# A change to a kernel

A Trainium2 kernel in raw Bass. Each change is traced through the code before it is run; then its result is given, and at the end why.

## The inputs

From the reference program:

~~~python
D_MODEL = 1024
BATCH = 1
SEQ = 128
DEPTH = 1
DEC_BATCH = 1
DEC_SEQ = 512
PAST_LEN = 128
GRID_W = 64
HG_HEADS = 4
HG_DK = 128
HG_DV = 128
HG_CHUNK = 64
DA_HEADS = 4
DA_DQK = 64
DA_DV = 2 * DA_DQK
Q_BLOCK = 128
N_EXPERTS = 16
EC_CAPACITY = 2
D_FF_EXPERT = 1024
ROPE_BASE = 10000.0
EPS = 1e-6
HG_W = HG_HEADS * HG_DK
HG_WV = HG_HEADS * HG_DV
DA_WQK = DA_HEADS * 2 * DA_DQK
DA_WV = DA_HEADS * DA_DV
SPLIT_SIZES = (HG_W, HG_W, HG_W, HG_WV, HG_WV, DA_WQK, DA_WQK, DA_WV, 2 * D_MODEL)
N_IN = sum(SPLIT_SIZES)
kernel_name = 'hybrid_hgrn2_diffattn_ec_moe_diffusion_step'
_drawn_inputs = setup_inputs
def setup_inputs(seed: int = 0) -> dict:
    key = jax.random.key(seed)
    ks = jax.random.split(key, 26)
    def nrm(k, shape, s):
        return jax.random.normal(k, shape, jnp.float32) * s
    D = D_MODEL
    return {
        'x_prompt': nrm(ks[0], (BATCH, SEQ, D), 1.0),
        'x_sample': nrm(ks[1], (DEC_BATCH, DEC_SEQ, D), 1.0),
        'cache_k': nrm(ks[2], (DEC_BATCH, DEPTH, PAST_LEN, DA_HEADS, 2, DA_DQK), 1.0),
        'cache_v': nrm(ks[3], (DEC_BATCH, DEPTH, PAST_LEN, DA_HEADS, DA_DV), 1.0),
        'state_hgrn': nrm(ks[4], (DEC_BATCH, DEPTH, 2, HG_HEADS, HG_DK, HG_DV), 0.5),
        'c': nrm(ks[5], (DEC_BATCH, D), 1.0),
        'c_ctx': nrm(ks[6], (D,), 1.0),
        'norm1_w': 1.0 + nrm(ks[7], (DEPTH, D), 0.02),
        'norm2_w': 1.0 + nrm(ks[8], (DEPTH, D), 0.02),
        'w_mod': nrm(ks[9], (DEPTH, D, 6 * D), 0.5 * D ** -0.5),
        'b_mod': nrm(ks[10], (DEPTH, 6 * D), 0.02),
        'w_in': nrm(ks[11], (DEPTH, D, N_IN), D ** -0.5),
        'b_gate': nrm(ks[12], (DEPTH, 2 * D), 0.02),
        'hgrn_lb_logits': nrm(ks[13], (2, DEPTH + 1, HG_W), 0.1),
        'hgrn_norm_w': 1.0 + nrm(ks[14], (DEPTH, HG_HEADS, HG_DV), 0.02),
        'qk_norm_w': 1.0 + nrm(ks[15], (DEPTH, 2, DA_DQK), 0.02),
        'diff_lambda': nrm(ks[16], (DEPTH, 4, DA_DQK), 0.1),
        'diff_subln_w': 1.0 + nrm(ks[17], (DEPTH, DA_DV), 0.02),
        'w_branch_hgrn': nrm(ks[18], (DEPTH, HG_WV, D), HG_WV ** -0.5),
        'w_branch_attn': nrm(ks[19], (DEPTH, DA_WV, D), DA_WV ** -0.5),
        'w_out': nrm(ks[20], (DEPTH, D, D), D ** -0.5),
        'router_w': nrm(ks[21], (DEPTH, D, N_EXPERTS), D ** -0.5),
        'w_exp_gate': nrm(ks[22], (DEPTH, N_EXPERTS, D, D_FF_EXPERT), D ** -0.5),
        'w_exp_up': nrm(ks[23], (DEPTH, N_EXPERTS, D, D_FF_EXPERT), D ** -0.5),
        'w_exp_down': nrm(ks[24], (DEPTH, N_EXPERTS, D_FF_EXPERT, D), D_FF_EXPERT ** -0.5),
    }
def setup_inputs(seed=0):
    import zlib
    import numpy as np
    out = dict(_drawn_inputs(seed))
    spreads = {}
    factors = {'cache_k': 3.467,
     'cache_v': 2.863,
     'state_hgrn': 8.0,
     'norm1_w': 3.01,
     'norm2_w': 8.0,
     'b_gate': 8.0,
     'hgrn_norm_w': 8.0,
     'qk_norm_w': 2.776,
     'diff_lambda': 7.664,
     'diff_subln_w': 25.076}
    for name, (base, spread) in spreads.items():
        noise = np.random.default_rng([zlib.crc32(name.encode()), seed]).standard_normal(out[name].shape)
        drawn = base * np.exp(spread * noise) if base else spread * noise
        out[name] = jnp.asarray(drawn.astype(out[name].dtype))
    for name, factor in factors.items():
        out[name] = (out[name] * factor).astype(out[name].dtype)
    return out
~~~

## The kernel

This version passes the check below. Parts that the changes do not touch are left out, as marked.

~~~python
from contextlib import ExitStack
import concourse.bass as bass
from concourse import mybir
F32 = mybir.dt.float32
F32R = mybir.dt.float32r
U32 = mybir.dt.uint32
U8 = mybir.dt.uint8
I32 = mybir.dt.int32
ALU = mybir.AluOpType
ACT = mybir.ActivationFunctionType
AX_X = mybir.AxisListType.X
P = 128
D = 1024
KD = D // P
NCTX, NLAT, NPAST = 128, 512, 128
T = NCTX + NLAT
NT = T // P
H = 4
DQK = 64
NE = 16
CAP_LAT, CAP_CTX = 2 * NLAT // NE, 2 * NCTX // NE
CAP = CAP_LAT + CAP_CTX
EPS = 1e-6
SCALE = DQK ** -0.5
LAM_INIT = 0.2
LEVELS = 7
C_HQ, C_FF, C_FB, C_HI, C_HG, C_DQ, C_DK, C_DV, C_GL = (512 * i for i in range(9))
TOK = [C_DQ, C_DK, C_DV, C_HI, C_HG]
K_ID, K_MASK, K_RESET, K_SEL, K_COS, K_SIN = 0, 128, 128 + 14 * 64, 1664, 2048, 2304
K_N = K_SIN + 256
M8 = 14 * 64 // 4
K_COLS = 245
def fused_step(nc, A, outs):
    y_prompt, y_sample, new_k, new_v, new_state = outs
    xn_rows = nc.dram_tensor("xn_rows", (T, D), F32, kind="Internal").ap()
    y_rows = nc.dram_tensor("y_rows", (T, D), F32, kind="Internal").ap()
    gl_raw = nc.dram_tensor("gl_raw", (16, P, T), F32, kind="Internal").ap()
    w_in, w_mod = A["w_in"][0], A["w_mod"][0]
    x_tile = [A["x_prompt"][0]] + [A["x_sample"][0, i * P:(i + 1) * P, :] for i in range(4)]
    with ExitStack() as ctx:
        def sem(name):
            return ctx.enter_context(nc.semaphore(name))
        N_ARENA = 30680
        arena = ctx.enter_context(nc.sbuf_tensor("arena", [P, N_ARENA], F32))[:, :]
        top = [0]
        def take(n):
            a = arena[:, top[0]:top[0] + n]
            top[0] += n
            assert top[0] <= N_ARENA, (top[0], N_ARENA)
            return a
        NRAW = 3
        raw = [take(2048) for _ in range(NRAW)]
        o_x = top[0]
        X = take(12544)
# ... lines 55 to 70 left out
        def late(k, n):
            return rest[:, k - K_RESET:k - K_RESET + n]
# ... lines 73 to 77 left out
        def col(n):
            at[0] += n
            return cols[:, at[0] - n:at[0]]
# ... lines 81 to 112 left out
        def part(base, n):
            return X[:, base:base + n]
# ... lines 115 to 130 left out
        QB = part(11264, 1280).rearrange("p (d t) -> p d t", d=2)
# ... lines 132 to 136 left out
        E = [part(4480, 1280).rearrange("p (d t) -> p d t", d=2), part(5760, 1280).rearrange("p (d t) -> p d t", d=2)]
        KS = [part(b, 1280).rearrange("p (d t) -> p d t", d=2) for b in (7040, 11264)]
        QC = [part(b, 640).rearrange("p (d t) -> p d t", d=2) for b in (8320, 10624)]
        attn = part(8960, 640)
        SC = part(9600, 768).rearrange("p (d j e) -> p d j e", d=2, j=3)
        SO = part(10368, 256).rearrange("p (d e) -> p d e", d=2)
# ... lines 143 to 174 left out
        NRE = 6
# ... lines 176 to 179 left out
        NHL = 3
        Wh = [ctx.enter_context(nc.sbuf_tensor(f"w_hi{s}", [P, 2048], F32R))[:, :] for s in range(NHL)]
        Wl = [ctx.enter_context(nc.sbuf_tensor(f"w_lo{s}", [P, 2048], F32R))[:, :] for s in range(NHL)]
        act_hi = ctx.enter_context(nc.sbuf_tensor("act_hi", [P, KD, T], F32R))[:, :, :]
        act_lo = ctx.enter_context(nc.sbuf_tensor("act_lo", [P, KD, T], F32R))[:, :, :]
        brow = arena[:, o_vso + 2048:o_vso + 2560]
        yq = [v_hg, arena[:, o_vso + 2560:o_vso + 5120].rearrange("p (i n) -> p i n", i=NT)]
        kctx = yq[1][:, 0, :]
        xh, xl = (w[:, 0, :].rearrange("p (k t) -> p k t", k=KD) for w in (act_hi, act_lo))
        ah, al = (w[:, 1, :].rearrange("p (k t) -> p k t", k=KD) for w in (act_hi, act_lo))
        PS = ctx.enter_context(nc.psum_tensor("ps", [P, 4096], F32))[:, :]
        def pair(n):
            return PS[:, 1024 * n:1024 * n + 1024]
        def bank(b):
            return PS[:, 512 * b:512 * b + 512]
        xpsum = pair(3).rearrange("p (k t) -> p k t", k=KD)[:, :, 0:CAP]
        def as2(a):
            return a.rearrange("p (b t) -> p b t", b=2)[:, :, 0:320]
        def halves(a):
            return a.rearrange("p (b t) -> p b t", b=2)
        full = [sem(f"psum_full{n}") for n in range(4)]
        free = [sem(f"psum_free{n}") for n in range(4)]
        ledger = [0] * 4
        USE = {}
        def use(key, pr, units=2, beside=0):
            assert key not in USE
            USE[key] = (pr, ledger[pr] - beside, ledger[pr] + units, units)
            ledger[pr] += units
        PIECES, RAWNO, SPLITNO, RELEASE = [], {}, {}, {}
        def piece(key, srcs, split=True):
            RAWNO[key] = len(PIECES)
            if split:
                SPLITNO[key] = len(SPLITNO)
            PIECES.append((key, srcs, split))
        def rows(w, c0, n, k0, k):
            return w[k0 * P:(k0 + k) * P, c0:c0 + n].rearrange("(k p) n -> p k n", p=P)
        def mod_pieces(j):
            for s in range(2):
                piece(("mod", j, s), [(0, 512, 4, rows(w_mod, 512 * j, 512, 4 * s, 4))], split=False)
        ITER = [(h, i) for h in range(H) for i in range(NT)]
        NI = len(ITER)
        STEPS = []
        for j in range(4):
            mod_pieces(j)
            STEPS.append(("mod", j))
        for i in range(NT):
            STEPS.append(("xT", i))
        STEPS.append(("split",))
        def gl_piece(c):
            piece(("gl", c), [(0, 256, 8, rows(w_in, C_GL + 256 * c, 256, 0, 8))])
        def head_pieces(h):
            piece(("f", h), [(0, 128, 8, rows(w_in, C_FF + 128 * h, 128, 0, 8)), (1024, 128, 8, rows(w_in, C_FB + 128 * h, 128, 0, 8))])
            piece(("q", h), [(0, 128, 8, rows(w_in, C_HQ + 128 * h, 128, 0, 8))])
        def br_piece(b, n):
            w = A[("w_branch_hgrn", "w_branch_attn")[b]][0]
            piece(("br", b, n), [(0, 512, 4, rows(w, 512 * n, 512, 0, 4))])
        def out_piece(n, s):
            piece(("out", n, s), [(0, 512, 4, rows(A["w_out"][0], 512 * n, 512, 4 * s, 4))])
        def split(*key):
            STEPS.append(("sp", key))
        for g in range(5):
            for s in range(2):
                piece(("tok", g, s), [(0, 512, 4, rows(w_in, TOK[g], 512, 4 * s, 4))])
        for c in range(5):
            gl_piece(c)
        head_pieces(0)
        head_pieces(1)
        gl_piece(5)
        head_pieces(2)
        mod_pieces(6)
        gl_piece(6)
        head_pieces(3)
        mod_pieces(7)
        gl_piece(7)
        br_piece(0, 0)
        br_piece(1, 0)
        mod_pieces(8)
        br_piece(0, 1)
        mod_pieces(9)
        mod_pieces(4)
        br_piece(1, 1)
        mod_pieces(5)
        for n in range(2):
            for s in range(2):
                out_piece(n, s)
        order = [k for k, _, sp in PIECES if sp]
        for key in order[0:2]:
            split(*key)
        for n in range(10):
            g, s = n // 2, n % 2
            split(*order[n + 2])
            STEPS.append(("tok", g, s))
            if s == 0 and g in (1, 2):
                STEPS.append(("qkT", g - 1))
        def half(k, pr):
            STEPS.append(("gl", k // 2, k % 2, pr))
        def drain(k):
            STEPS.append(("glv", k // 2, k % 2))
        at_da = {2: ("gl", 2), 6: ("gl", 3), 10: ("gl", 4), 14: ("f", 0), 18: ("q", 0)}
        STEPS.append(("da", -1))
        for n in range(NI + 2):
            STEPS.append(("da", n))
            if 1 <= n - 1 <= 20:
                drain(n - 2)
            if n in at_da:
                split(*at_da[n])
            if 1 <= n <= 20:
                half(n - 1, 3)
        def projections(h):
            return [("pf", h, 0, 0), ("pf", h, 0, 1), ("pf", h, 1, 0), ("pf", h, 1, 1), ("pq", h, 0), ("pq", h, 1)]
        split("f", 1)
        STEPS += projections(0)[0:2] + [("f", 0, 0)] + projections(0)[2:4] + [("f", 0, 1)]
        split("q", 1)
        STEPS += projections(0)[4:6]
        STEPS += [("fa", 0, 0), ("fa", 0, 1), ("q", 0)]
        split("gl", 5)
        STEPS += [("pre", 0), ("diag", 0)]
        LEVEL_SPLITS = {(0, 4): ("f", 2), (0, 6): ("q", 2), (1, 0): ("gl", 6), (1, 4): ("f", 3), (1, 6): ("q", 3), (2, 0): ("gl", 7),
                        (2, 4): ("br", 0, 0), (2, 6): ("br", 1, 0), (3, 0): ("br", 0, 1)}
        for h in range(H):
            todo = projections(h + 1) if h + 1 < H else []
            k0 = 20 + 4 * h
            for lv in range(LEVELS):
                if (h, lv) in LEVEL_SPLITS:
                    split(*LEVEL_SPLITS[h, lv])
                STEPS.append(("lev", h, lv))
                if todo:
                    STEPS.append(todo.pop(0))
                if h + 1 < H and lv in (3, 5):
                    STEPS.append(("f", h + 1, lv // 2 - 1))
                if h + 1 < H and lv in (4, 6):
                    STEPS.append(("fa", h + 1, lv // 2 - 2))
                if lv == 0:
                    if h:
                        STEPS.append(("sq", h - 1))
                        drain(k0 - 1)
                        STEPS.append(("oT", h - 1))
                    STEPS.append(("dattn", h))
            if h + 1 < H:
                half(k0, 1)
            STEPS.append(("prep", h))
            if h + 1 < H:
                drain(k0)
                STEPS.append(("q", h + 1))
            STEPS.append(("mod", 6 + h))
            if h + 1 < H:
                half(k0 + 1, 1)
                drain(k0 + 1)
            STEPS.append(("states", h))
            if h + 1 < H:
                half(k0 + 2, 1)
                drain(k0 + 2)
            STEPS.append(("o", h))
            if h + 1 < H:
                STEPS += [("pre", h + 1), ("diag", h + 1)]
                half(k0 + 3, 0)
            else:
                STEPS += [("mod", 4), ("sq", h), ("oT", h)]
        LATE = [4, 5, 10, 11]
        for c in range(8):
            STEPS.append(("mrg", c))
            if c == 3:
                split("br", 1, 1)
                split("out", 0, 0)
                STEPS.append(("mod", 5))
        for n in range(2):
            for s in range(2):
                if (n, s) == (0, 0):
                    split("out", 0, 1)
                    split("out", 1, 0)
                if (n, s) == (0, 1):
                    split("out", 1, 1)
                STEPS.append(("out", n, s))
        for i in range(NT + 1):
            STEPS.append(("h2T", i))
        for j in LATE[2:]:
            mod_pieces(j)
            STEPS.append(("mod", j))
        STEPS.append(("top",))
        def modpair(j):
            return 3 if 6 <= j < 10 else 2
        for st in STEPS:
# ... lines 362 to 373 left out
            elif k == "xT":
                use(("xT", st[1]), 3)
            elif k in ("tok", "out") and st[2] == 0:
                for i in range(NT):
                    use((k, st[1], i), i // 2, 1, i % 2)
# ... lines 379 to 381 left out
            elif k == "da":
# ... lines 383 to 386 left out
                if 0 <= n < NI:
                    use(("AT", n), 2)
            elif k == "pf" and st[3] == 0:
                use(("f", st[1], st[2]), st[2])
            elif k == "pq" and st[2] == 0:
                use(("q", st[1]), 0)
            elif k == "diag":
# ... lines 394 to 399 left out
            elif k == "states":
# ... lines 401 to 404 left out
                use(("U", h, 1), 2, 1, 1)
            elif k == "gl":
                pr = st[3]
                if pr == 3:
                    use(("gl", st[1], st[2]), pr)
                else:
                    use(("gl", st[1], st[2]), pr, 1, 1)
            elif k == "mrg":
                c = st[1]
# ... lines 414 to 423 left out
        def filled(eng, key):
            eng.wait_ge(full[USE[key][0]], USE[key][2])
        def release(ins, key):
            return ins.then_inc(free[USE[key][0]], USE[key][3])
        def begin(pe, key):
            if USE[key][1]:
                pe.wait_ge(free[USE[key][0]], USE[key][1])
        def wrote(ins, key):
            return ins.then_inc(full[USE[key][0]], USE[key][3])
# ... lines 433 to 469 left out
        count = [0] * NRAW
        for n, (key, srcs, split) in enumerate(PIECES):
            count[n % NRAW] += 16 * len(srcs)
            rawfill[key] = count[n % NRAW]
        modno = {}
        for key, srcs, split in PIECES:
            if not split:
                modno[key] = len(modno) + 1
        used, nw, nr = {}, 0, 0
        for key, _, _ in PIECES:
            k = key[0]
            if k == "mod":
# ... lines 482 to 494 left out
            elif k == "q":
                used[key] = (full[0], USE[key][2])
            elif k == "gl":
                pr, _, made, _ = USE["gl", 2 * key[1] + 1, 1]
                used[key] = (full[pr], made)
            elif k == "br":
                c = 4 * key[2] + 3
                used[key] = (full[USE[("my", c)][0]], USE[("my", c)][2])
        def landed(eng, key):
            eng.wait_ge(s_raw[RAWNO[key] % NRAW], rawfill[key])
        def rawv(key):
            return raw[RAWNO[key] % NRAW]
        def hl(key):
            s = SPLITNO[key] % NHL
            return Wh[s], Wl[s]
        SPLITS = [k for k, _, sp in PIECES if sp]
        assert [st[1] for st in STEPS if st[0] == "sp"] == SPLITS
        def gl_bank(c, b):
            pr = USE["gl", c, b][0]
            return bank(7) if pr == 3 else bank(2 * pr + b)
        oaT = pair(2)[:, 640:640 + P]
        def oa_made(eng, n):
            if n + 2 < NI:
                filled(eng, ("AT", n + 2))
            else:
                eng.wait_ge(s_oaT, n + 3 - NI)
        def width(key):
            return 1024 if key[0] == "q" else 2048
        block = ctx.enter_context(nc.Block())
        @block.sync
        def _(sp):
            small = [
                (ident, A["const"][:, K_ID:K_ID + 128]),
                (rest, A["const"][:, K_RESET:K_N]),
                (cols, A["cols"]),
                (mask32, A["const"][:, K_MASK:K_RESET]),
                (lamv, A["diff_lambda"][0].partition_broadcast(P)),
                (ckT.rearrange("p h t -> p (h t)"), A["ckT"]),
                (cv, A["cache_v"][0, 0].rearrange("t h d -> t (h d)")),
            ]
            for dst, src in small[0:3]:
                sp.dma_start(dst, src).then_inc(s_small, 16)
            def load(n):
                key, srcs, split = PIECES[n]
                if n >= NRAW:
                    old = PIECES[n - NRAW][0]
                    if old in SPLITNO:
                        sp.wait_ge(s_lo, SPLITNO[old] + 1)
                    else:
                        sp.wait_ge(*used[old])
                for off, cols, k, src in srcs:
                    dst = raw[n % NRAW][:, off:off + cols * k].rearrange("p (k n) -> p k n", k=k)
                    sp.dma_start(dst, src).then_inc(s_raw[n % NRAW], 16)
            def load_x(i):
                if i >= 2:
                    filled(sp, ("xT", i - 2))
                sp.dma_start(xt[i % 2], x_tile[i]).then_inc(s_x[i % 2], 16)
            def load_brow(j):
                sp.dma_start((brow11 if j == 11 else brow)[0:1, :], A["b_mod"][0:1, 512 * j:512 * j + 512]).then_inc(s_brow11 if j == 11 else s_brow, 16)
            load(0)
            load(1)
            load_x(0)
            load(2)
            load_x(1)
            for dst, src in small[3:]:
                sp.dma_start(dst, src).then_inc(s_late, 16)
            for n in range(3, 8):
                load(n)
            for i in range(2, NT):
                load_x(i)
            out_at = {"nk": RAWNO[("tok", 3, 1)], "nv": RAWNO[("tok", 4, 1)]}
            for n in range(8, len(PIECES) - 1):
                if n == out_at["nk"]:
                    sp.wait_ge(s_qr, 2 * NT)
                    sp.dma_start(new_k[0, 0].rearrange("t h m d -> t (h m d)"), kctx).then_inc(s_nk, 16)
                    for d in range(2):
                        sp.dma_start(state0[:, d], A["state_hgrn"][0, 0, d].rearrange("h k e -> k h e")).then_inc(s_st0, 16)
                if n == out_at["nv"]:
                    sp.wait_ge(free[USE[("tok", 2, 0)][0]], USE[("tok", 2, 0)][2])
                    sp.dma_start(new_v[0, 0].rearrange("t h d -> t (h d)"), vd[:, 0, :]).then_inc(s_nv, 16)
                if n == RAWNO[("br", 1, 1)]:
                    filled(sp, ("o", H - 1))
                    load_brow(4)
                    for b in range(2):
                        sp.wait_ge(s_gst[b], 16 * 16)
                    for c in range(8):
                        sp.dma_start(gate[:, c::8, :], gl_raw[c::8].rearrange("j p t -> p j t")).then_inc(s_gin[c], 16)
                if n == RAWNO[("out", 0, 0)]:
                    filled(sp, ("g1", 4, 1))
                    load_brow(5)
                load(n)
                old = next((k for k, lag in ((PIECES[n - 3][0], 3), (PIECES[n - 6][0], 6)) if k[0] == "gl" and (k[1] < 5) == (lag == 3)), None)
                if old:
                    for k in range(4 * old[1], 4 * old[1] + 4):
                        sp.wait_ge(free[USE["gl", k // 2, k % 2][0]], USE["gl", k // 2, k % 2][2])
                        sp.dma_start(gl_raw[k // 2, :, 320 * (k % 2):320 * (k % 2) + 320], gst[k % 2]).then_inc(s_gst[k % 2], 16)
                if n == RAWNO[("out", 0, 0)]:
                    sp.wait_ge(s_mg, 8)
                    for i in range(NT):
                        sp.dma_start(x1[:, i, :], x_tile[i]).then_inc(s_x1in, 16)
                    sp.dma_start(router, A["router_w"][0].rearrange("(k p) e -> p k e", p=P)).then_inc(s_x1in, 16)
            filled(sp, ("g1", 5, 1))
            load_brow(10)
            load_brow(11)
            for i in range(NT):
                sp.wait_ge(s_x1, NT + i + 1)
                sp.dma_start(y_rows[i * P:(i + 1) * P, :], x1[:, i, :]).then_inc(s_yrow, 16)
            for i in range(NT):
                sp.wait_ge(s_xn2, i + 1)
                sp.dma_start(xn_rows[i * P:(i + 1) * P, :], xn2[i % 2]).then_inc(s_xrow[i % 2], 16)
            load(len(PIECES) - 1)
            wg, wu, wd = (A[n][0] for n in ("w_exp_gate", "w_exp_up", "w_exp_down"))
            def epiece(w, e, k, slot):
                src = w[bass.ds(e, 1), bass.ts(k, 2 * P), :].rearrange("a (k p) n -> p (a k) n", p=P)
                sp.dma_start(eraw[slot].rearrange("p (k n) -> p k n", k=2), src).then_inc(s_er[slot], 16)
            sp.wait_ge(s_yrow, 16 * NT)
            sp.wait_ge(s_xn2, NT)
            sp.wait_ge(s_sq2, NT)
            for n in range(8):
                if n == NRE - NRAW:
                    sp.wait_ge(s_lo, len(SPLITS))
                    sp.wait_ge(*used[("mod", LATE[-1], 1)])
                if n >= NRE:
                    sp.wait_ge(s_el, n - NRE + 1)
                epiece(wg if n < 4 else wu, 0, n % 4, n % NRE)
            with sp.Fori(1, NE) as e:
                for j in range(12):
                    sp.wait_ge(s_el, e * 12 + (j - 4 - NRE + 1))
                    if j < 4:
                        epiece(wg, e, j, (j + 2) % NRE)
                    elif j < 8:
                        epiece(wu, e, j - 4, (j + 2) % NRE)
                    else:
                        epiece(wd, e - 1, j - 8, (j + 2) % NRE)
            for j in range(4):
                sp.wait_ge(s_el, 188 + j - NRE + 1)
                epiece(wd, NE - 1, j, (188 + j) % NRE)
            sp.wait_ge(s_scat, 16 * NE)
            sp.dma_start(y_prompt[0], y_rows[0:NCTX, :]).then_inc(s_yout, 16)
            sp.dma_start(y_sample[0], y_rows[NCTX:T, :]).then_inc(s_yout, 16)
            sp.wait_ge(s_nk, 16)
            sp.wait_ge(s_nv, 16)
            sp.wait_ge(s_st, 16 * H)
            sp.wait_ge(s_yout, 32)
        @block.gpsimd
        def _(pool):
            g = nc.gpsimd
            chain = [0]
            def link(ins):
                chain[0] += 1
                ins.then_inc(s_pool, 1)
                pool.wait_ge(s_pool, chain[0])
            g.memset(negh, -0.5).then_inc(s_neg, 1)
            pool.wait_ge(s_neg, 1)
            def rroot(out, ss, n, sig, w):
                link(g.tensor_scalar(out, ss, 1.0 / n, EPS, ALU.mult, ALU.add))
                g.tensor_tensor(out, out, negh[:, 0:w], ALU.pow).then_inc(sig, 1)
# ... lines 652 to 674 left out
            def fetch():
                g.indirect_dma_start(out=xg[0:CAP, :], out_offset=None, in_=xn_rows,
                                     in_offset=bass.IndirectOffsetOnAxis(ap=icur[0:CAP, 0:1], axis=0)).then_inc(s_gath, 16)
            def gather(e):
                pool.wait_ge(s_xgT, e)
                g.tensor_copy(icur[0:CAP, 0:1], iT[0:CAP, bass.ds(e, 1)]).then_inc(s_icp, 1)
                pool.wait_ge(s_icp, e + 1)
                pool.sem_inc(s_go, 1)
                fetch()
            def scatter(e):
                g.tensor_copy(iscat[0:CAP, 0:1], iT[0:CAP, bass.ds(e, 1)]).then_inc(s_icq, 1)
                pool.wait_ge(s_icq, e + 1)
                pool.wait_ge(s_y, e + 1)
                pool.sem_inc(s_go, 1)
                g.indirect_dma_start(out=y_rows, out_offset=bass.IndirectOffsetOnAxis(ap=iscat[0:CAP, 0:1], axis=0),
                                     in_=ye[0:CAP, :], in_offset=None, compute_op=ALU.add).then_inc(s_scat, 16)
                pool.wait_ge(s_scat, 16 * e + 16)
            g.tensor_copy(icur[0:CAP, 0:1], iT[0:CAP, 0:1]).then_inc(s_icp, 1)
# ... lines 693 to 702 left out
        def _(act):
# ... lines 704 to 706 left out
            def square_x(t):
                act.wait_ge(s_x[t % 2], 16 * (t // 2 + 1))
                if t:
                    act.wait_ge(s_sq1, t)
                a.activation(sq1, xt[t % 2], ACT.Square, accum_out=ss1[:, t:t + 1]).then_inc(s_sq1, 1)
# ... lines 712 to 714 left out
            def hi(key):
                n, w = SPLITNO[key], width(key)
                landed(act, key)
                if n >= NHL:
                    act.wait_ge(*used[SPLITS[n - NHL]])
                a.activation(hl(key)[0][:, 0:w], rawv(key)[:, 0:w], ACT.Copy).then_inc(s_hi, 1)
            def evac(dst, key, func=ACT.Copy, src=None, **kw):
                filled(act, key)
                release(a.activation(dst, src, func, **kw), key)
            def da_exp(n):
                h, i = ITER[n]
                nk = 640 if i else 128
                act.wait_ge(s_nm, n + 1)
                for m in range(2):
                    filled(act, ("s", n, m))
                    release(a.activation(pm[n % 2][m][:, 0:nk], pair(m)[:, 0:nk], ACT.Exp, scale=SCALE,
                                         bias=nm[n % 2][:, m:m + 1], accum_out=zz[n % 2][:, m:m + 1]), ("s", n, m))
            for n, st in enumerate(STEPS):
# ... lines 733 to 744 left out
                elif k == "xT":
# ... lines 746 to 748 left out
                    if i + 2 < NT:
                        square_x(i + 2)
                elif k == "tok" and st[2] == 1:
                    g = st[1]
                    for i in range(NT):
# ... lines 754 to 796 left out
                elif k == "f":
                    h, d = st[1], st[2]
                    if h and d == 0:
                        act.wait_ge(s_scan, h)
                        filled(act, ("diag", h - 1))
# ... lines 802 to 832 left out
                elif k == "glv":
                    _, c, b = st
                    if c:
                        act.wait_ge(s_gst[b], 16 * c)
                    filled(act, ("gl", c, b))
                    release(a.activation(gst[b], gl_bank(c, b)[:, 0:320], ACT.Identity, bias=bgate[:, c:c + 1]), ("gl", c, b))
                elif k == "mrg":
                    if st[1] == 0:
                        filled(act, ("gl", 15, 1))
                        act.wait_ge(free[3], USE["oT", H - 1][2])
                        for c in range(8):
# ... lines 844 to 863 left out
            def xhi(e):
                act.wait_ge(s_xgf, e + 1)
                a.activation(xh, xgt3, ACT.Copy).then_inc(s_xgh, 1)
            def ahi(e):
                act.wait_ge(s_aT, e + 1)
                a.activation(ah, xpsum, ACT.Copy).then_inc(s_ahi, 1)
            def silu(e):
                act.wait_ge(s_eu, e * 12)
                act.wait_ge(s_aT, e)
                a.activation(aa[0:CAP, :], pair(0)[0:CAP, :], ACT.Silu).then_inc(s_silu, 1)
            def body(e, last=False):
                for j in range(12):
                    ehi_at(e, j)
                    if j == 3:
                        ahi(e - 1)
                    if j == 7:
                        silu(e)
                    if j == 10 and not last:
                        xhi(e + 1)
            def ehi_at(e, j):
                act.wait_ge(s_er[(j + 2) % NRE], (e * 2 + (j - 4) // 6 + 1) * 16)
                act.wait_ge(s_eu, e * 12 + (j - 6))
                a.activation(Wh[(j + 2) % NHL], eraw[(j + 2) % NRE], ACT.Copy).then_inc(s_eh, 1)
# ... lines 887 to 906 left out
        def _(dve):
            v = nc.vector
            chain = [0]
            def link(ins):
                chain[0] += 1
                ins.then_inc(s_v, 1)
                dve.wait_ge(s_v, chain[0])
            count = {}
            def own(sig):
                count[sig.name] = count.get(sig.name, 0) + 1
                dve.wait_ge(sig, count[sig.name])
            def read(key):
                dve.wait_ge(free[USE[key][0]], USE[key][2])
            def lo(key):
                n, w = SPLITNO[key], width(key)
                dve.wait_ge(s_hi, n + 1)
                h_, l_ = hl(key)
                v.tensor_tensor(l_[:, 0:w], rawv(key)[:, 0:w], h_[:, 0:w].bitcast(F32), ALU.subtract).then_inc(s_lo, 1)
            def norm_x(t):
                dve.wait_ge(s_r1, t + 1)
                v.tensor_scalar(xt[t % 2], xt[t % 2], rs1[:, t:t + 1], None, ALU.mult).then_inc(s_xn, 1)
                own(s_xn)
            def norm_x2(t):
                dve.wait_ge(s_r2, t + 1)
                if t >= 2:
                    dve.wait_ge(s_xrow[t % 2], 16 * (t // 2))
                v.tensor_scalar(xn2[t % 2], x1[:, t, :], rs2[:, t:t + 1], None, ALU.mult).then_inc(s_xn2, 1)
                own(s_xn2)
            def sum_q(g, i):
                dve.wait_ge(s_sqq, 5 * g + i + 1)
                v.tensor_reduce(ssq[:, 5 * g + i, :], sqq.rearrange("p (g e) -> p g e", g=8), AX_X, ALU.add).then_inc(s_rdq, 1)
                own(s_rdq)
# ... lines 939 to 963 left out
            def da_max(n):
                nk = 640 if ITER[n][1] else 128
                for m in range(2):
                    filled(dve, ("s", n, m))
                    link(v.tensor_reduce(mx[:, m:m + 1], pair(m)[:, 0:nk], AX_X, ALU.max))
                v.tensor_scalar(nm[n % 2], mx, -SCALE, None, ALU.mult).then_inc(s_nm, 1)
                own(s_nm)
            def da_comb(n):
                nk = 640 if ITER[n][1] else 128
                dve.wait_ge(free[1], USE[("s", n, 1)][2])
                dve.wait_ge(free[0], USE[("s", n, 0)][2])
                z, r = zz[n % 2], rz[n % 3]
                link(v.reciprocal(r, z))
                link(v.scalar_tensor_tensor(out=mix, in0=r[:, 1:2], scalar=z[:, 0:1], in1=lam[:, 0:1], op0=ALU.mult, op1=ALU.mult))
                p0, p1 = (q[:, 0:nk] for q in pm[n % 2])
                v.scalar_tensor_tensor(out=p0, in0=p1, scalar=mix, in1=p0, op0=ALU.mult, op1=ALU.add).then_inc(s_A, 1)
                own(s_A)
            def da_norm(n):
                dve.wait_ge(s_ro, n + 1)
                if n:
                    oa_made(dve, n - 1)
                v.tensor_scalar(onb, bank(6)[:, 0:P], rso, rz[n % 3][:, 0:1], ALU.mult, ALU.mult).then_inc(s_onb, 1)
                own(s_onb)
            def blocks(a, lv):
                return a.rearrange("p (g b) -> p g b", b=128 >> lv)
            def part_of(a, lv, second):
                half = 64 >> lv
                b = blocks(a, lv)
                return b[:, :, half:2 * half] if second else b[:, :, 0:half]
            def sub(h, lv):
                half = 64 >> lv
                e = E[lv % 2]
                shape = [P, NT * 64 // half, half]
                f, b = blocks(bb[:, 0, :], lv), blocks(bb[:, 1, :], lv)
                rf = f[:, :, half - 1:half].broadcast_to(shape)
                rb = b[:, :, half:half + 1].broadcast_to(shape)
                link(v.tensor_tensor(part_of(e[:, 0, :], lv, 1), f[:, :, half:2 * half], rf, ALU.subtract))
                link(v.tensor_tensor(part_of(e[:, 0, :], lv, 0), rf, f[:, :, 0:half], ALU.subtract))
                link(v.tensor_tensor(part_of(e[:, 1, :], lv, 0), b[:, :, 0:half], rb, ALU.subtract))
                v.tensor_tensor(part_of(e[:, 1, :], lv, 1), rb, b[:, :, half:2 * half], ALU.subtract).then_inc(s_sub, 1)
                own(s_sub)
            def place(h, lv):
                nb, half = 1 << lv, 64 >> lv
                for d in range(2):
                    filled(dve, ("lev", h, lv, d))
                    out = attn.rearrange("p (c g b) -> p c g b", c=NT, g=nb)
                    out = out[:, :, :, half:2 * half] if d == 0 else out[:, :, :, 0:half]
                    msk = masks[:, d, lv, :].rearrange("p (c g j) -> p c g j", c=1, g=nb).broadcast_to([P, NT, nb, half])
                    src = bank(4 + 2 * (lv % 2) + d)[:, 0:320].rearrange("p (c g j) -> p c g j", c=NT, g=nb)
                    release(v.copy_predicated(out, msk, src), ("lev", h, lv, d))
                    read(("lev", h, lv, d))
# ... lines 1015 to 1027 left out
            for n, st in enumerate(STEPS):
                k = st[0]
                if k == "sp":
                    lo(st[1])
                elif k == "mod" and st[1] not in LATE:
                    j = st[1]
                    filled(dve, ("modcol", j))
# ... lines 1035 to 1043 left out
                elif k == "xT":
# ... lines 1045 to 1061 left out
                    own(s_hl)
                elif k == "tok" and st[2] == 1 and st[1] < 2:
                    g = st[1]
                    for i in range(NT + 1):
# ... lines 1066 to 1069 left out
                elif k == "da":
                    n_ = st[1]
                    if n_ == -1:
                        v.tensor_scalar(subln8, subln, 1.0 - LAM_INIT, None, ALU.mult).then_inc(s_tbl, 1)
                        own(s_tbl)
                        da_max(0)
# ... lines 1076 to 1118 left out
                elif k == "lev":
# ... lines 1120 to 1123 left out
                    if lv >= 2:
                        filled(dve, ("lev", h, lv - 2, 1))
                    elif lv == 1 and h:
                        filled(dve, ("oT", h - 1))
                    half = 64 >> lv
# ... lines 1129 to 1159 left out
                elif k == "states":
# ... lines 1161 to 1163 left out
                    for d in range(2):
                        filled(dve, ("U", h, d))
                        U = bank(4 + d).rearrange("p (s e) -> p s e", s=4)
                        v.tensor_copy(SO[:, d, :], U[:, 0, :]).then_inc(s_so, 1)
                        own(s_so)
                        for j in range(3):
                            c = 1 + j if d == 0 else 4 - j
                            at = P * c + (P - 1 if d == 0 else 0)
                            old = state0[:, d, h, :] if j == 0 else SC[:, d, j - 1, :]
                            ins = v.scalar_tensor_tensor(out=SC[:, d, j, :], in0=old, scalar=E[1][:, d, at:at + 1], in1=U[:, 1 + j, :],
                                                         op0=ALU.mult, op1=ALU.add)
                            if j < 2:
# ... lines 1176 to 1191 left out
                elif k == "mrg":
# ... lines 1193 to 1213 left out
                    if c == 7:
                        for q in range(8):
# ... lines 1216 to 1218 left out
                            own(s_mgl)
                elif k == "out" and st[2] == 1:
                    nh = st[1]
                    if nh == 0:
# ... lines 1223 to 1264 left out
                elif k == "top":
# ... lines 1266 to 1275 left out
                    link(v.tensor_copy(idxf[0:NE, 0:CAP], idxu[0:NE, 0:CAP]))
                    v.tensor_scalar(idxf[0:NE, 0:CAP_LAT], idxf[0:NE, 0:CAP_LAT], float(NCTX), None, ALU.add).then_inc(s_gi, 1)
                    own(s_gi)
                    filled(dve, ("gi",))
# ... lines 1280 to 1286 left out
            def elo(sl, ready, slot):
                dve.wait_ge(s_eh, ready)
                v.tensor_tensor(Wl[sl], eraw[slot], Wh[sl].bitcast(F32), ALU.subtract).then_inc(s_el, 1)
            def xmod(e):
                dve.wait_ge(s_xgT, e + 1)
                v.tensor_tensor(xgt3, xpsum, A2f, ALU.mult).then_inc(s_xgm, 1)
                dve.wait_ge(s_xgm, e + 1)
                v.tensor_tensor(xgt3, xgt3, B2f, ALU.add).then_inc(s_xgf, 1)
                dve.wait_ge(s_xgf, e + 1)
            def xlo(e):
                dve.wait_ge(s_xgh, e + 1)
                v.tensor_tensor(xl, xgt3, xh.bitcast(F32), ALU.subtract).then_inc(s_xgl, 1)
            def hidden(e, up_made):
                dve.wait_ge(s_silu, e + 1)
                dve.wait_ge(s_eu, up_made)
                v.tensor_tensor(aa[0:CAP, :], aa[0:CAP, :], pair(1)[0:CAP, :], ALU.mult).then_inc(s_a, 1)
            def alo(e):
                dve.wait_ge(s_ahi, e + 1)
                v.tensor_tensor(al, xpsum, ah.bitcast(F32), ALU.subtract).then_inc(s_alo, 1)
            def yout(e, first=False):
                dve.wait_ge(s_eu, min(e * 12 + 20, 12 * NE) if isinstance(e, int) else e * 12 + 20)
                if not first:
                    dve.wait_ge(s_scat, 16 * e)
                v.scalar_tensor_tensor(out=ye[0:CAP, :], in0=pair(2)[0:CAP, :], scalar=gT[0:CAP, bass.ds(e, 1)], in1=G2[0:CAP, :],
                                       op0=ALU.mult, op1=ALU.mult).then_inc(s_y, 1)
            def body(e, first=False, second=False, last=False):
                for j in range(12):
                    elo((j + 2) % NHL, e * 12 + (j - 3), (j + 2) % NRE)
                    if j == 3:
                        alo(e - 1)
                    if j == 4 and not first:
                        yout(e - 2, first=second)
                    if j == 9 and not last:
                        xmod(e + 1)
                    if j == 10:
# ... lines 1322 to 1345 left out
        def _(pe):
            t = nc.tensor
            def mm3(out, s, m, start, stop):
                (sh, sl), (mh, ml) = s, m
                t.matmul(out, sh, mh, start=start, stop=False)
                t.matmul(out, sh, ml, start=False, stop=False)
                return t.matmul(out, sl, mh, start=False, stop=stop)
            def both(key, k):
                a, b = hl(key)
                return [w[:, 0:width(key)].rearrange("p (k n) -> p k n", k=k) for w in (a, b)]
            def rows_group(kind, g, s):
# ... lines 1357 to 1359 left out
                for i in range(NT):
                    if s == 0:
                        begin(pe, (kind, g, i))
                    for kk in range(4):
                        kt = 4 * s + kk
                        if kind == "out" and g == 0 and i == 0:
                            pe.wait_ge(s_mgl, kt + 1)
                        tok = slice(P * i, P * i + P)
# ... lines 1368 to 1372 left out
            def columns(pr, wh, wl, a0, nk):
                for b in range(2):
                    ins = column_half(pr, b, wh, wl, a0, nk)
                return ins
            def column_half(pr, b, wh, wl, a0, nk):
                tok = slice(320 * b, 320 * b + 320)
                for kk in range(nk):
                    ins = mm3(bank(2 * pr + b)[:, 0:320], (wh[:, kk, :], wl[:, kk, :]),
                              (act_hi[:, a0 + kk, tok], act_lo[:, a0 + kk, tok]), kk == 0, kk == nk - 1)
                return ins
            def scores(n):
                h, i = ITER[n]
                for m in range(2):
                    r = slice(64 * m, 64 * m + 64)
                    begin(pe, ("s", n, m))
                    q = qT[r, h, P * i:P * i + P]
                    if i == 0:
                        ins = t.matmul(pair(m)[:, 0:P], q, kT[r, h, 0:P], start=True, stop=True)
                    else:
                        t.matmul(pair(m)[:, 0:512], q, kT[r, h, P:T], start=True, stop=True)
                        ins = t.matmul(pair(m)[:, 512:640], q, ckT[r, h, :], start=True, stop=True)
                    wrote(ins, ("s", n, m))
            pe.wait_ge(s_small, 48)
            for n, st in enumerate(STEPS):
# ... lines 1397 to 1530 left out
                elif k == "o":
# ... lines 1532 to 1536 left out
                    for c in range(NT):
                        tok = slice(P * c, P * c + P)
                        ins = t.matmul(pair(3)[:, tok], attn[:, tok], v_hg[:, c, hs], start=True, stop=c == 0)
                        if c:
                            for d in range(2):
                                j = c - 1 if d == 0 else 4 - c
                                S = state0[:, d, h, :] if j == 0 else SC[:, d, j - 1, :]
                                ins = t.matmul(pair(3)[:, tok], QB[:, d, tok], S, start=False, stop=d == 1)
                    wrote(ins, ("o", h))
                elif k == "oT":
# ... lines 1547 to 1551 left out
                    wrote(ins, ("oT", h))
                elif k == "gl":
                    _, c, b, _ = st
                    key = ("gl", c // 2)
                    pe.wait_ge(s_lo, SPLITNO[key] + 1)
                    wh, wl = (w[:, :, P * (c % 2):P * (c % 2) + P] for w in both(key, 8))
                    begin(pe, ("gl", c, b))
                    tok = slice(320 * b, 320 * b + 320)
                    for kk in range(8):
                        ins = mm3(gl_bank(c, b)[:, 0:320], (wh[:, kk, :], wl[:, kk, :]), (act_hi[:, kk, tok], act_lo[:, kk, tok]), kk == 0, kk == 7)
                    wrote(ins, ("gl", c, b))
                elif k == "mrg":
                    c = st[1]
                    for b in range(2):
                        if c == 0:
                            pe.wait_ge(s_otl, 4 * b + 4)
                        key = ("br", b, c // 4)
                        pe.wait_ge(s_lo, SPLITNO[key] + 1)
                        wh, wl = (w[:, :, P * (c % 4):P * (c % 4) + P] for w in both(key, 4))
# ... lines 1571 to 1602 left out
            def turn_x(e, first=False):
                pe.wait_ge(s_gath, (e + 1) * 16)
                for q in range(KD):
                    ins = t.transpose(pair(3)[:, P * q:P * q + CAP], xg[0:CAP, P * q:P * q + P], ident[0:CAP, 0:CAP])
                ins.then_inc(s_xgT, 1)
            def piece_mm(pr, ready, sl, hi_, lo_, j):
                pe.wait_ge(s_el, ready)
                wh, wl = (w[sl].rearrange("p (k n) -> p k n", k=2) for w in (Wh, Wl))
                for kk in range(2):
                    kt = 2 * j + kk
                    for b in range(2):
                        cs = slice(512 * b, 512 * b + 512)
                        ins = mm3(bank(2 * pr + b)[0:CAP, :], (hi_[:, kt, :], lo_[:, kt, :]), (wh[:, kk, cs], wl[:, kk, cs]), kt == 0, kt == 7)
                ins.then_inc(s_eu, 1)
            def turn_a(e):
                pe.wait_ge(s_a, e + 1)
                for q in range(KD):
                    ins = t.transpose(pair(3)[:, P * q:P * q + CAP], aa[0:CAP, P * q:P * q + P], ident[0:CAP, 0:CAP])
                ins.then_inc(s_aT, 1)
            def body(e, first=False, last=False):
                for j in range(12):
# ... lines 1624 to 1626 left out
                    if j == 4:
                        pe.wait_ge(s_a, e)
                    if j == 6 and not last:
                        pe.wait_ge(s_alo, e)
                        turn_x(e + 1)
# ... lines 1632 to 1658 left out
_INS = ['x_prompt', 'x_sample', 'cache_v', 'state_hgrn', 'w_mod', 'b_mod', 'w_in', 'diff_lambda', 'w_branch_hgrn', 'w_branch_attn', 'w_out', 'router_w', 'w_exp_gate', 'w_exp_up', 'w_exp_down']
_OUTS = [((1, 128, 1024), 'float32'), ((1, 512, 1024), 'float32'), ((1, 1, 128, 4, 2, 64), 'float32'),
         ((1, 1, 128, 4, 128), 'float32'), ((1, 1, 2, 4, 128, 128), 'float32')]
def tables():
# ... lines 1663 to 1677 left out
    tok = np.arange(NLAT)
    ang = np.stack([(tok // 64).astype(np.float32)[:, None] * f, (tok % 64).astype(np.float32)[:, None] * f], 1)
    co, si = np.cos(ang), np.sin(ang)
    co = np.stack([co, co], 2).reshape(4, P, 64)
# ... lines 1682 to 1689 left out
def columns_of(x):
    import numpy as np
    def by_p(a, k):
        return np.moveaxis(a.reshape(-1, k, P), 2, 0)
    parts = [by_p(x["norm1_w"], 8), by_p(x["norm2_w"], 8),
             np.stack([by_p(x["c_ctx"], 8)[:, 0], by_p(x["c"], 8)[:, 0]], 2),
             by_p(x["b_mod"], 48), by_p(x["b_gate"], 16), x["hgrn_norm_w"][0].T, x["diff_subln_w"].T,
             by_p(x["hgrn_lb_logits"], 4), np.broadcast_to(x["qk_norm_w"].reshape(1, 128), (P, 128))]
    return np.ascontiguousarray(np.concatenate([a.reshape(P, -1) for a in parts], 1))
def kernel(**inputs):
# ... lines 1700 to 1705 left out
    for name in _INS:
        a = _np.ascontiguousarray(inputs[name])
        arrays[f"in_{name}_dram"] = a
        A[name] = nc.dram_tensor(f"in_{name}_dram", a.shape, _mybir.dt.from_np(a.dtype), kind="ExternalInput").ap()
# ... lines 1710 to 1712 left out
    for name, a in laid.items():
        arrays[name + "_dram"] = a
        A[name] = nc.dram_tensor(name + "_dram", a.shape, F32, kind="ExternalInput").ap()
    outs = []
    for i, (shape, dtype) in enumerate(_OUTS):
        dt = _mybir.dt.from_np(_np.dtype(dtype))
        outs.append(nc.dram_tensor(f"out_{i}_dram", shape, dt, kind="ExternalOutput").ap())
# ... lines 1720 to 1723 left out
~~~

## The check

Each version is built for the chip and then run in the instruction-level simulator with its race detector on. The run must end, and the outputs must be finite and agree with the reference within bounds. A version can fail by a data race, a semaphore race, a deadlock, NaN or inf, wrong values, a read of memory that it has not written, or a refusal by the build. The simulator fills memory that was never written with NaN and refuses most reads of bytes that still belong to an earlier tile.

## Change 1, to the kernel above

~~~diff
--- before.py
+++ after.py
@@ -244,16 +244,14 @@
             gl_piece(c)
         head_pieces(0)
         head_pieces(1)
-        gl_piece(5)
-        head_pieces(2)
-        mod_pieces(6)
-        gl_piece(6)
-        head_pieces(3)
-        mod_pieces(7)
+        for h in range(H - 2):
+            gl_piece(5 + h)
+            mod_pieces(6 + h)
+            head_pieces(2 + h)
         gl_piece(7)
+        mod_pieces(8)
         br_piece(0, 0)
         br_piece(1, 0)
-        mod_pieces(8)
         br_piece(0, 1)
         mod_pieces(9)
         mod_pieces(4)
@@ -279,12 +277,11 @@
         STEPS.append(("da", -1))
         for n in range(NI + 2):
             STEPS.append(("da", n))
-            if 1 <= n - 1 <= 20:
-                drain(n - 2)
             if n in at_da:
                 split(*at_da[n])
             if 1 <= n <= 20:
                 half(n - 1, 3)
+                drain(n - 1)
         def projections(h):
             return [("pf", h, 0, 0), ("pf", h, 0, 1), ("pf", h, 1, 0), ("pf", h, 1, 1), ("pq", h, 0), ("pq", h, 1)]
         split("f", 1)
@@ -294,8 +291,8 @@
         STEPS += [("fa", 0, 0), ("fa", 0, 1), ("q", 0)]
         split("gl", 5)
         STEPS += [("pre", 0), ("diag", 0)]
-        LEVEL_SPLITS = {(0, 4): ("f", 2), (0, 6): ("q", 2), (1, 0): ("gl", 6), (1, 4): ("f", 3), (1, 6): ("q", 3), (2, 0): ("gl", 7),
-                        (2, 4): ("br", 0, 0), (2, 6): ("br", 1, 0), (3, 0): ("br", 0, 1)}
+        LEVEL_SPLITS = {(1, 0): ("f", 2), (1, 2): ("q", 2), (1, 5): ("gl", 6), (2, 0): ("f", 3), (2, 2): ("q", 3), (2, 5): ("gl", 7),
+                        (3, 0): ("br", 0, 0), (3, 2): ("br", 1, 0), (3, 4): ("br", 0, 1)}
         for h in range(H):
             todo = projections(h + 1) if h + 1 < H else []
             k0 = 20 + 4 * h
~~~

### Trace

1. The diff, hunk by hunk.
   - Hunk 1 reorders `PIECES` after `head_pieces(1)` to gl5, mod6, f2, q2, gl6, mod7, f3, q3, gl7, mod8, br00, br10, br01. This touches `raw` slots (n % 3), `s_raw`, `s_lo`, `used`, and the places where SP stores `gst` to `gl_raw`.
   - Hunk 2 moves the drain in the attention loop from `drain(n - 2)` before the split to `drain(n - 1)` right after `half(n - 1, 3)`. It touches bank 7, `gst[b]`, `s_gst[b]`, `free[3]`.
   - Hunk 3 moves the splits of f2, q2, gl6, f3, q3, gl7 and three br pieces to later levels. It touches `Wh`/`Wl` slots, `s_hi`, `s_lo`.

2. Does the split order still satisfy `assert [st[1] for st in STEPS if st[0] == "sp"] == SPLITS`? Split pieces after q1 run gl5, f2, q2, gl6, f3, q3, gl7, br00, br10, br01, br11, then the four out pieces. The steps give gl5 before `pre 0`, then (1,0) f2, (1,2) q2, (1,5) gl6, (2,0) f3, (2,2) q3, (2,5) gl7, (3,0), (3,2), (3,4), then br11 and the four out pieces. They are equal, so the assertion holds.

3. Is each split issued before its use? In head 1 `todo` pops pf(2) after level 0, and f2 is split just before that level. pq(2) comes after levels 4 and 5, with q2 split at level 2. The first gl6 half is `half(24, 1)` after level 6, with gl6 split at level 5. Head 2 is the same shape. Nothing is used before its split.

4. Are the three `Wh` slots free? `hi` waits `used[SPLITS[n - NHL]]`: f2 waits for f1, whose projections end in head 0; q2 for q1, likewise. gl6 waits for gl5, last used by `half(23, 0)` at the end of head 0. f3, q3, gl7 repeat this one head later, and br00, br10, br01 wait for f3, q3, gl7, all used in head 2. Every wait names earlier work.

5. Hunk 2: does the early drain read bank 7 properly? For n = 1, `half(0, 3)` writes it and ends with `wrote`; the drain does `filled(act, ("gl", 0, 0))` before reading, then releases. PE's `begin` for the next user waits on that release. Middle, n = 10: half 9 and drain 9, same key. Last, n = 20: half 19 and drain 19. The waits key on USE, and the halves keep their places in STEPS, so the ledger is unchanged.

6. Hunk 2 with the store back-pressure. Absolute piece numbers: mods 0..7, tok 8..17, gl0..gl4 18..22, f0 23, q0 24, f1 25, q1 26, gl5 27. A gl piece below 5 is stored at lag 3. gl0 is stored after `load(21)`, which waits only for gl0's own split, made before the attention loop. Drain 2 (c=1, b=0) needs `s_gst[0] >= 16`, from the store of k=0. gl4 is stored after `load(25)`, which waits for gl4's split at da 10; drain 18 (c=9, b=0) needs 144, met after the store of k=16. After gl4 each `s_gst[b]` reaches 160. This phase can complete.

7. Hunk 1, raw slots. New numbers: gl5 27, mod6 28 and 29, f2 30, q2 31, gl6 32, mod7 33 and 34, f3 35. Consumption in STEPS is gl5, mod6 (after `prep 0`), f2 at (1,0), q2, gl6, mod7, f3. That matches load order, so plain slot reuse looks fine. Does any other SP action hang on the position of a load?

8. It does: after `load(n)`, SP looks for an `old` gl piece with `(k[1] < 5) == (lag == 3)`. For gl5 (27) the lag is 6: at n = 30 the test is False == True and rejects it; at n = 33 it matches `PIECES[n - 6]`. So the stores of k = 20..23 are issued only after `load(33)`.

9. What does `load(33)` wait for? `old = PIECES[30][0]`, which is ("f", 2), a split piece: `sp.wait_ge(s_lo, SPLITNO[old] + 1)`. Split numbers: tok 0..9, gl0..4 10..14, f0 15, q0 16, f1 17, q1 18, gl5 19, f2 20. The wait is `s_lo >= 21`. That increment comes from DVE's `lo(("f", 2))`, which waits `s_hi >= 21` from ACT's `hi(("f", 2))`. Both stand at step (1,0), in head 1.

10. What does ACT do before that step? Head 0 has k0 = 20. After `prep 0` comes drain(20): c=10, b=0, `act.wait_ge(s_gst[b], 16 * c)` = 160, met. After `mod 6`, drain(21): c=10, b=1, 160, met. After `states 0`, drain(22): c=11, b=0, so `s_gst[0] >= 176`.

11. Who can supply the eleventh increment of 16 on `s_gst[0]`? Only the store loop in SP adds to it. gl0..gl4 give c = 0..9 on b=0, hence 160. The next is k = 20 of gl5, issued after `load(33)`. So ACT waits at drain(22) for SP, SP waits at `load(33)` for `s_lo` 21, DVE's lo waits for ACT's `hi` of f2, and that stands behind drain(22) in ACT's program. The cycle is closed. Waits execute in the sequencer's stream, so ACT cannot skip ahead to the `hi`.

12. Does the old placement have the same cycle? There the order was gl5 27, f2 28, q2 29, mod6 30 and 31, gl6 32, f3 33. `load(33)` waited for `used[("mod", 6, 0)]`, made by PE at `("mod", 6)`, which precedes drain(22). f2 and q2 were split at (0,4) and (0,6), so `load(31)` and `load(32)` were free too. The lag of 6 therefore worked with that order, and the difference explains step 11 rather than contradicting it. The left-out ACT lines cannot add a `hi` of f2, since its call follows the split step.

13. Could something fail earlier? Steps 2 to 6 found the assertion satisfied and nothing used before its split. Reused `gst`, bank 7 and `Wh`/`Wl` keep their waits. The stuck wait in head 0 does not depend on timing. The forecast is a hang in head 0, at the drain of gl column 11, half 0, with SP, ACT and DVE waiting in a ring.

Verdict before the run: it deadlocks (chance of passing: 3 in 100).

### Result

The version deadlocked.

~~~text
DeadlockException: Deadlock detected!
simulate(): machine quiescent with 32 timeline(s) still parked — deadlock:
  core 0 I-1264: parked on SemWait { wait: SyncWait { sync_type: semaphore, id: 196, ant_name: Some("s_gst0"), wait_mode: sem_ge_imm, wait_value: Some(176), wait_reg: None }, receive_overhead_ns: 4 }
  core 0 I-180: parked on SemWait { wait: SyncWait { sync_type: semaphore, id: 114, ant_name: Some("s_lo"), wait_mode: sem_ge_imm, wait_value: Some(21), wait_reg: None }, receive_overhead_ns: 0 }
  core 0 I-2691: parked on SemWait { wait: SyncWait { sync_type: semaphore, id: 113, ant_name: Some("s_hi"), wait_mode: sem_ge_imm, wait_value: Some(21), wait_reg: None }, receive_overhead_ns: 7 }
  core 0 I-583: parked on SemWait { wait: SyncWait { sync_type: semaphore, id: 162, ant_name: Some("s_rd5"), wait_mode: sem_ge_imm, wait_value: Some(1), wait_reg: None }, receive_overhead_ns: 35 }
[cut]
~~~

## Trying a fix

Steps 8 to 11 found this: ACT is parked on `s_gst0` 176, SP on `s_lo` 21 in `load(33)`, DVE on `s_hi` 21. The `gl5` store must leave after `load(32)`, which needs only `mod6`; lag 5 gives that, and `gl6` and `gl7` likewise.

~~~diff
--- before.py
+++ after.py
@@ -581,5 +581,5 @@
                     load_brow(5)
                 load(n)
-                old = next((k for k, lag in ((PIECES[n - 3][0], 3), (PIECES[n - 6][0], 6)) if k[0] == "gl" and (k[1] < 5) == (lag == 3)), None)
+                old = next((k for k, lag in ((PIECES[n - 3][0], 3), (PIECES[n - 5][0], 5)) if k[0] == "gl" and (k[1] < 5) == (lag == 3)), None)
                 if old:
                     for k in range(4 * old[1], 4 * old[1] + 4):
~~~

The store loops of gl5, gl6 and gl7 now follow loads 32, 37 and 42. Those loads wait at most for the mod step of the same head, which stands before the third drain. While SP waits for the fourth drain in the next head, the f or br piece split there is already requested. All 16 stores per buffer still precede `load(47)`. The left-out `used` entries of the mod pieces and later races that the deadlock hid are the remaining risk. Chance of passing: 88 in 100.

The patched version passed the check.

The run confirms that the ring is gone and that the moved drain, the reordered pieces and the later splits pass together; none was tested alone, and the patched version was not run on a chip. The patch cures the fault. In exchange, `load(33)` now also stands behind `drain(23)`, and likewise one head later. Splitting `("f", 2)` back in head 0 would also mend this head, but takes back part of the change. "needs only `mod6`" rests on left-out `used` lines.

## Why change 1 failed

The rule that decides the case comes from the code: each engine's waits block its later instructions, so a store at a fixed lag in the load stream inherits the wait of the load before it. Before the change that load's slot owner was half of a mod piece, used in the same head ahead of the drain that needs the store. A chip would hang too (not run); the Trainium skill's "Debugging Trainium Hangs" lists unsatisfiable semaphore waits as a cause.

The trace in hindsight. Steps 8 to 11 decided it, and they hold. Step 12 explains why the old order worked, though the `used` value of a mod piece is in left-out lines, so "made by PE at `("mod", 6)`" rests partly on inference; the patched version, which relies on the same entry, supports it. The result also settles that the run got past the split assertion of step 2 and the earlier drains of step 6. The trace named no second fault, and the patched version keeps the moved drain and the later splits.

To carry over. When a prefetch list is reordered and splits are moved later, recheck every store issued at a fixed lag in that load stream: no wait ahead of it in the stream may depend on work that itself stands behind the wait which the store feeds.
